# A change to a kernel

A Trainium2 kernel in Tile. Each change is traced through the code before it is run; then its result is given, and at the end why.

## The inputs

From the reference program:

~~~python
D_MODEL = 1024
BATCH = 1
SEQ = 1024
DEPTH = 1
ML_HEADS = 4
ML_HEAD_DIM = 256
ML_W = ML_HEADS * ML_HEAD_DIM
ML_CHUNK = 64
SC_W = D_MODEL
CONV_K = 3
SB_HEADS = 16
SB_HEAD_DIM = 64
SB_W = SB_HEADS * SB_HEAD_DIM
SB_BLOCK = 128
N_BRANCH = 3
D_FF = 4 * D_MODEL
EPS = 1e-6
SPLIT_SIZES = (ML_W, ML_W, ML_W, ML_W, ML_HEADS, ML_HEADS,
               SC_W, SC_W, SC_W,
               SB_W, SB_W, SB_W,
               D_MODEL, D_MODEL, D_MODEL)
N_IN = sum(SPLIT_SIZES)
kernel_name = "hybrid_mlstm_shortconv_stickbreaking_block"
_drawn_inputs = setup_inputs
def setup_inputs(seed: int = 0) -> dict:
    key = jax.random.key(seed)
    ks = jax.random.split(key, 16)
    nrm = jax.random.normal
    x = nrm(ks[0], (BATCH, SEQ, D_MODEL), jnp.float32)
    norm_mix_g = 1.0 + 0.02 * nrm(ks[1], (DEPTH, D_MODEL), jnp.float32)
    w_in = nrm(ks[2], (DEPTH, D_MODEL, N_IN), jnp.float32) * D_MODEL ** -0.5
    b_if = jnp.concatenate([
        0.1 * nrm(ks[3], (DEPTH, ML_HEADS), jnp.float32),
        jnp.linspace(3.0, 6.0, ML_HEADS, dtype=jnp.float32)[None, :]
        + 0.1 * nrm(ks[4], (DEPTH, ML_HEADS), jnp.float32)], axis=-1)
    ml_norm_g = 1.0 + 0.02 * nrm(ks[5], (DEPTH, ML_W), jnp.float32)
    conv_w = nrm(ks[6], (DEPTH, CONV_K, SC_W), jnp.float32) * CONV_K ** -0.5
    w_ml_proj = nrm(ks[7], (DEPTH, ML_W, D_MODEL), jnp.float32) * ML_W ** -0.5
    w_sc_proj = nrm(ks[8], (DEPTH, SC_W, D_MODEL), jnp.float32) * SC_W ** -0.5
    w_sb_proj = nrm(ks[9], (DEPTH, SB_W, D_MODEL), jnp.float32) * SB_W ** -0.5
    w_out = nrm(ks[10], (DEPTH, D_MODEL, D_MODEL), jnp.float32) * D_MODEL ** -0.5
    norm_mlp_g = 1.0 + 0.02 * nrm(ks[11], (DEPTH, D_MODEL), jnp.float32)
    w_up = nrm(ks[12], (DEPTH, D_MODEL, D_FF), jnp.float32) * D_MODEL ** -0.5
    w_down = nrm(ks[13], (DEPTH, D_FF, D_MODEL), jnp.float32) * D_FF ** -0.5
    norm_final_g = 1.0 + 0.02 * nrm(ks[14], (D_MODEL,), jnp.float32)
    return {"x": x, "norm_mix_g": norm_mix_g, "w_in": w_in, "b_if": b_if,
            "ml_norm_g": ml_norm_g, "conv_w": conv_w, "w_ml_proj": w_ml_proj,
            "w_sc_proj": w_sc_proj, "w_sb_proj": w_sb_proj, "w_out": w_out,
            "norm_mlp_g": norm_mlp_g, "w_up": w_up, "w_down": w_down,
            "norm_final_g": norm_final_g}
def setup_inputs(seed=0):
    import zlib
    import numpy as np
    out = dict(_drawn_inputs(seed))
    spreads = {}
    factors = {'ml_norm_g': 6.076, 'norm_mlp_g': 3.568, 'norm_final_g': 2.872}
    for name, (base, spread) in spreads.items():
        noise = np.random.default_rng([zlib.crc32(name.encode()), seed]).standard_normal(out[name].shape)
        drawn = base * np.exp(spread * noise) if base else spread * noise
        out[name] = __import__('jax').numpy.asarray(drawn.astype(out[name].dtype))
    for name, factor in factors.items():
        out[name] = (out[name] * factor).astype(out[name].dtype)
    return out
~~~

## The kernel

This version passes the check below. Parts that the changes do not touch are left out, as marked.

~~~python
from collections import deque
from contextlib import ExitStack
import concourse.bass as bass
import concourse.tile as tile
from concourse import mybir
from concourse.masks import make_identity
from concourse._compat import with_exitstack
F32 = mybir.dt.float32
F32R = mybir.dt.float32r
AF = mybir.ActivationFunctionType
ALU = mybir.AluOpType
PSUM = bass.MemoryType.PSUM
DRAM = bass.MemoryType.DRAM
P = 128
S = 1024
D = 1024
KO = D // P
FF = 4096
EPS = 1e-6
GW = 516
WW = 1056
WP = WW // 2
C_Q, C_K, C_V, C_O = 0, 1024, 2048, 3072
C_SCB, C_SCC, C_SCU = 4104, 5128, 6152
C_SBQ, C_SBK, C_SBV = 7176, 8200, 9224
C_GML, C_GSC, C_GSB = 10248, 11272, 12296
N_R, N_F = 64, 23
N_RAW, N_HI, N_LO, N_SM = 2, 5, 5, 160
GROUPS = ((0, 1), (2, 3), (4, 5, 6, 7))
AHEAD = 2000
NSC = 4
# ... lines 32 to 50 left out
):
    nc = tc.nc
    x, out = x[0], out[0]
    w_in, w_out, w_up, w_down = w_in[0], w_out[0], w_up[0], w_down[0]
    w_ml_proj, w_sc_proj, w_sb_proj = w_ml_proj[0], w_sc_proj[0], w_sb_proj[0]
    cp = ctx.enter_context(tc.tile_pool(name="cp", bufs=1))
    pp = ctx.enter_context(tc.tile_pool(name="pp", bufs=1, space=PSUM))
    dr = ctx.enter_context(tc.tile_pool(name="dr", bufs=1, space=DRAM))
    owner = {}
    class Ring:
        def __init__(self, tiles, tag):
            self.tag, self.tiles = tag, list(tiles)
            self.free = deque(tiles)
            for t in tiles:
                owner[id(t)] = self
        def get(self):
            assert self.free, self.tag
            return self.free.popleft()
        def carve(self, tag, n):
            return Ring([self.get() for _ in range(n)], tag)
        def absorb(self, *rings):
            for r in rings:
                for t in r.tiles:
                    owner[id(t)] = self
                self.free.extend(r.free)
    def free(*ts):
        for t in ts:
            owner[id(t)].free.append(t)
    def ring(pool, tag, n, shape, dt):
        return Ring([pool.tile(shape, dt, tag=f"{tag}{i}", name=f"{tag}{i}") for i in range(n)], tag)
    ring_r = ring(cp, "gr", N_R, [P, GW], F32R)
    ring_f = ring(cp, "gf", N_F, [P, GW], F32)
    ring_wr = ring(cp, "wr", N_RAW, [P, WW], F32)
# ... lines 84 to 87 left out
    def g(name):
        return rings[name].get()
    def plan(base, **counts):
        for n, c in counts.items():
            rings[n] = base.carve(n, c)
    def unplan(base, *names):
        base.absorb(*[rings.pop(n) for n in names])
    smalls = cp.tile([P, N_SM], F32, tag="smalls", name="smalls")
    small_at = [0]
    def small(n=1):
        o = small_at[0] if small_at[0] + n <= N_SM else 0
        small_at[0] = o + n
        return smalls[:, o:o + n]
    def f32(ap):
        return ap.bitcast(F32)
    mm = nc.tensor.matmul
    def mm3(ps, lh, ll, rh, rl, start, stop, chain=False):
        mm(ps, lh, rh, start=start, stop=False, skip_group_check=chain)
        mm(ps, lh, rl, start=False, stop=False, skip_group_check=chain)
        mm(ps, ll, rh, start=False, stop=stop, skip_group_check=chain)
    def split(hi, lo, src, scale=None):
        if scale is None:
            nc.scalar.activation(hi, src, AF.Copy)
            nc.vector.tensor_tensor(lo, src, f32(hi), ALU.subtract)
        else:
            nc.scalar.activation(hi, src, AF.Copy, scale=scale)
            nc.vector.scalar_tensor_tensor(lo, src, scale, f32(hi), ALU.mult, ALU.subtract)
    def load_split(src, k, parts):
        raw = ring_wr.get()
        n = k * src.shape[-1]
        dst = raw[:, :n]
        nc.sync.dma_start(dst if k == 1 else dst.rearrange("p (k c) -> p k c", k=k), src)
        w = n // len(parts)
        for i, (hi, lo) in enumerate(parts):
            split(hi[:, :w], lo[:, :w], raw[:, i * w:(i + 1) * w])
        free(raw)
    def load_w(w, k0, k, c0, n, kp):
        parts = [(ring_wh.get(), ring_wl.get()) for _ in range(k // kp)]
        load_split(w[k0 * P:(k0 + k) * P, c0:c0 + n].rearrange("(k p) c -> p k c", p=P), k, parts)
        return parts
# ... lines 128 to 142 left out
    def dense_ws(w, c0, rhs, evac):
        for _ in steps_ws(w, c0, rhs, evac):
            pass
    def steps_as(c0, n, evac, order=range(8), parts=None, need=None):
        for tt in order:
            yield need
# ... lines 149 to 161 left out
    def dense_as(*a, **k):
        for _ in steps_as(*a, **k):
            pass
    ident = cp.tile([P, P], F32, tag="ident", name="ident")
    make_identity(nc, ident)
    gmix = cp.tile([P, KO], F32, tag="gmix", name="gmix")
    gml = cp.tile([P, KO], F32, tag="gml", name="gml")
    cw = cp.tile([P, 3, KO], F32, tag="cw", name="cw")
    bif = cp.tile([P, 8], F32, tag="bif", name="bif")
    mhalf = cp.tile([P, 4], F32, tag="mhalf", name="mhalf")
    one_c = cp.tile([P, 1], F32, tag="one_c", name="one_c")
    nc.vector.memset(mhalf, -0.5)
    nc.vector.memset(one_c, 1.0)
    def rstd_of(dst, ssq, n, w=1):
        ms = small(4)
        nc.vector.tensor_scalar(ms[:, :w], ssq, 1.0 / n, EPS, ALU.mult, ALU.add)
        nc.gpsimd.tensor_tensor(dst, ms[:, :w], mhalf[:, :w], ALU.pow)
    plan(banks, tp=2)
    hT = [[None, None] for _ in range(KO)]
    xs = [None] * 8
    def load_x(tt):
        xs[tt] = [ring_f.get(), ring_f.get()]
        for c in range(2):
            eng = nc.scalar if c and tt == 0 else nc.sync
            eng.dma_start(xs[tt][c][:, :512], x[tt * P:(tt + 1) * P, c * 512:(c + 1) * 512])
# ... lines 187 to 200 left out
        for tt in grp:
# ... lines 202 to 229 left out
        for tt in grp:
            free(*xs[tt])
    yml_d = [dr.tile([P, S], F32, tag=f"yml{i}", name=f"yml{i}") for i in range(8)]
    ysc_d = [dr.tile([P, S], F32, tag=f"ysc{i}", name=f"ysc{i}") for i in range(8)]
    ysb_d = [dr.tile([P, S], F32, tag=f"ysb{i}", name=f"ysb{i}") for i in range(8)]
    mb_d = [dr.tile([4, 512], F32, tag=f"mb{i}", name=f"mb{i}") for i in range(2)]
    dec_d = dr.tile([4, 4], F32, tag="decd", name="decd")
    colq = cp.tile([P, 8, 4, 4], F32, tag="colq", name="colq")
    decb = cp.tile([P, 4, 4], F32, tag="decb", name="decb")
    gcol = cp.tile([P, 8, 8], F32, tag="gcol", name="gcol")
# ... lines 240 to 287 left out
        def ev_o(tt, ps):
            if tt % 2 == 0:
                st["e"][tt // 2] = g("e")
            e = st["e"][tt // 2][:, (tt % 2) * 256:(tt % 2 + 1) * 256]
            if h == 3:
                nc.vector.tensor_tensor(gcol[:, tt, :], ps[:, 256:264], bif, ALU.add)
            nc.vector.tensor_scalar(e, ps[:, 0:256], -1.0, 87.0, ALU.mult, ALU.min)
            nc.scalar.activation(e, e, AF.Exp)
# ... lines 296 to 298 left out
        def ev_q(j):
            def f(th, ps):
                hi, lo = g("q"), g("q")
                split(hi[:, :512], lo[:, :512], ps)
                st["q"][j][th] = (hi, lo)
            return f
        def ev_k(j):
            def f(th, ps):
                k = g("k32")
                hi, lo = g("k"), g("k")
                nc.scalar.activation(k[:, :512], ps, AF.Copy, scale=0.0625)
                split(hi[:, :512], lo[:, :512], k[:, :512])
                st["k"][j][th] = (hi, lo)
                st["k32"][j][th] = k
            return f
        def ev_v(tt, ps):
            v = g("v")
            split(v[:, 0:256], v[:, 258:514], ps[:, :256])
            nc.gpsimd.memset(f32(v[:, 256:257]), 1.0)
            nc.gpsimd.memset(f32(v[:, 257:258]), 0.0)
            nc.gpsimd.memset(f32(v[:, 514:516]), 0.0)
            st["v"][tt] = v
# ... lines 321 to 447 left out
        def ev(tt, ps):
            v = g("V")
            v4 = v[:, 0:512].rearrange("p (a b d) -> p a b d", a=2, b=4)
            p4 = ps[:, 0:256].rearrange("p (a b d) -> p a b d", a=2, b=2)
            split(v4[:, :, 0::3, :], v4[:, :, 1:3, :], p4)
            vt[tt] = v
        def whole(f):
            next(f)
            yield "V", 8
            yield from f
        return vt, whole(steps_as(C_SBV + j4 * 256, 256, ev, range(7, -1, -1)))
    def sb_qk(p):
        Q = [[None, None], [None, None]]
        T = [[None, None] for _ in range(4)]
        A, B, r = slice(0, 64), slice(64, 128), slice(0, 512)
        def cp(dst, src):
            nc.sync.dma_start(f32(dst), f32(src))
        def ev_q(th, ps):
            a, b, lo = g("Q"), g("Q"), g("Q")
            split(a[:, r], lo[:, r], ps)
            cp(b[B, r], lo[B, r])
            cp(b[A, r], a[B, r])
            cp(a[B, r], lo[A, r])
            free(lo)
            Q[0][th], Q[1][th] = a, b
        def ev_k(th, ps):
            t1, t2, t3, t4 = [g("T") for i in range(4)]
            split(t1[:, r], t3[:, r], ps)
            for s, d in ((t1, t2), (t3, t4)):
                cp(d[A, r], s[B, r])
                cp(d[B, r], s[B, r])
            for s in (t1, t3):
                cp(s[B, r], s[A, r])
            for i, t in enumerate((t1, t2, t3, t4)):
                T[i][th] = t
# ... lines 483 to 561 left out
    BANK = (0, 2, 0, 1, 0, 1, 0)
    FIRST = (True, True, False, True, False, False, False)
    ORDER = (0, 3, 2, 1, 4, 5, 6)
    def move(src, dst, n=None):
        ts = [src.free.popleft() for _ in range(len(src.free) if n is None else n)]
        for t in ts:
            owner[id(t)] = dst
        dst.tiles.extend(ts)
        dst.free.extend(ts)
        return ts
    def pool_tt(dst, a, b, op):
        nc.gpsimd.tensor_tensor(dst[:, :512], a[:, :512], b[:, :512], op)
    def left(get, a11, a12, a21, a22):
        s1, s2, s3, s4 = [get() for _ in range(4)]
        pool_tt(s1, a21, a22, ALU.add)
        pool_tt(s2, s1, a11, ALU.subtract)
        pool_tt(s3, a11, a21, ALU.subtract)
        pool_tt(s4, a12, s2, ALU.subtract)
        return (a11, a12, s2, s1, s3, s4, a22), (s1, s2, s3, s4)
    def right(get, b11, b12, b21, b22):
        t1, t2, t3, t4 = [get() for _ in range(4)]
        pool_tt(t1, b12, b11, ALU.subtract)
        pool_tt(t2, b22, t1, ALU.subtract)
        pool_tt(t3, b22, b12, ALU.subtract)
        pool_tt(t4, b21, t2, ALU.subtract)
        return (b11, b21, t2, t1, t3, b22, t4), (t1, t2, t3, t4)
    def blocks_load(w, c0, get):
        a = [[None, None], [None, None]]
        for k in range(2):
            for n in range(2):
                q = get()
                a[n][k] = q
                nc.sync.dma_start(q[:, :512].rearrange("p (k c) -> p k c", k=4),
                                  w[k * 512:(k + 1) * 512, c0 + n * P:c0 + (n + 1) * P]
                                  .rearrange("(k p) c -> p k c", p=P))
        return a
    def w_part(wts, src):
        wh, wl = wts.get(), wts.get()
        split(wh[:, :512], wl[:, :512], src[:, :512])
        return wh, wl
    t_d = [[dr.tile([P, 512], F32, tag=f"td{i}_{k}", name=f"td{i}_{k}") for k in range(4)] for i in range(4)]
    def sums_h(k, ring):
        b11, b12, b21, b22 = [ring.get() for _ in range(4)]
        for t, (hi, lo) in zip((b11, b12, b21, b22), (hT[k][0], hT[k][1], hT[4 + k][0], hT[4 + k][1])):
            pool_tt(t, f32(hi), f32(lo), ALU.add)
        for i, (d, p, q) in enumerate(((b11, b12, b11), (b12, b22, b12), (b22, b22, b11), (b21, b21, b22))):
            pool_tt(d, p, q, ALU.subtract)
            nc.sync.dma_start(t_d[i][k], d[:, :512])
        free(b11, b12, b21, b22)
    def sc_unit(ct):
        cs, zs = [None, None], [None, None]
        def ev_c(th, ps):
            cs[th] = g("sc")
            nc.scalar.activation(cs[th][:, :512], ps, AF.Copy)
        def ev_u(th, ps):
            z = g("sc")
            zs[th] = z
            if th == 0:
                nc.gpsimd.memset(z[:, 0:2], 0.0)
            else:
                nc.gpsimd.tensor_copy(z[:, 0:2], zs[0][:, 512:514])
            nc.vector.tensor_tensor(z[:, 2:514], cs[th][:, :512], ps, ALU.mult)
            t = cs[th]
            nc.vector.tensor_scalar(t[:, :512], z[:, 2:514], cw[:, 2, ct:ct + 1], None, ALU.mult)
            nc.vector.scalar_tensor_tensor(t[:, :512], z[:, 1:513], cw[:, 1, ct:ct + 1], t[:, :512], ALU.mult, ALU.add)
            nc.vector.scalar_tensor_tensor(t[:, :512], z[:, 0:512], cw[:, 0, ct:ct + 1], t[:, :512], ALU.mult, ALU.add)
            if th == 1:
                free(*zs)
        def ev_b(th, ps):
            t = cs[th]
            nc.vector.tensor_tensor(t[:, :512], t[:, :512], ps, ALU.mult)
            nc.sync.dma_start(ysc_d[ct][:, th * 512:(th + 1) * 512], t[:, :512])
            free(t)
        return [(C_SCC + ct * P, ev_c), (C_SCU + ct * P, ev_u), (C_SCB + ct * P, ev_b)]
    def free_all(a):
        for r in a:
            for hl in r:
                free(*hl)
    merged = [[None, None] for _ in range(KO)]
    mhl = [[None, None] for _ in range(KO)]
    sg_d = [[[dr.tile([P, 512], F32, tag=f"sg{b}_{i}_{t}", name=f"sg{b}_{i}_{t}") for t in range(2)] for i in range(KO)]
            for b in range(3)]
    plan(banks, acc=2, z=2, av=2)
    plan(ring_r, q=8, k=8, v=8, ph=4, ks=2, C=2)
    plan(ring_f, e=4, k32=4, nmb=2, C32=1, ft=8, sc=4)
    for h in (3, 0, 1, 2):
        st = ml_proj(h)
        with tc.high_priority(offset=AHEAD):
            ml_attn(h, st)
        sums_h(h, rings["sc"])
    unplan(ring_r, "q", "k", "v", "ph", "ks", "C")
    unplan(ring_f, "e", "k32", "nmb", "C32", "ft")
    plan(ring_r, Q=6, T=10, V=8, ah=8)
    plan(ring_f, u=6, be=10, yo=2, avt=1)
    conv = [u for ct in range(NSC) for u in sc_unit(ct)]
    fill = []
    def step():
        for f in fill:
            if (f[1] is None or len(rings[f[1][0]].free) >= f[1][1]) and len(ring_wh.free) >= f[2]:
                f[1] = next(f[0], False)
                f[2] = f[3]
                if f[1] is False:
                    fill.remove(f)
                return True
        return False
    def add(*gens, parts=2, later=0):
        for f in gens:
            fill.append([f, next(f), parts, later])
    def chain(units):
        for c0, ev in units:
            yield from steps_ws(w_in, c0, hT, ev)
    def gate_block(ct):
        def ev_g(th, ps):
            t = g("sc")
            nc.scalar.activation(t[:, :512], ps, AF.Sigmoid)
            nc.sync.dma_start(sg_d[0][ct][th], t[:, :512])
            free(t)
        return [(C_GML + ct * P, ev_g)]
    def apply(p, G, hh, ga, vt):
        while [f for f in fill if f[0] is vgen[id(vt)]]:
            assert step()
        yo = yos.pop() if hh else g("yo")
        yo = sb_av(p, G, hh, ga, vt, yo)
        if hh == 0:
            yos.append(yo)
        elif p % 2 == 1:
            free(vt[2 * G + 1], vt[2 * G])
    yos = []
    vt, gv = sb_v(0)
    vgen = {id(vt): gv}
    Q, T, gq, gk = sb_qk(0)
    add(gk, gq)
    add(gv, parts=4)
    late = None
    for p in range(8):
        while step():
            pass
        assert not [f for f in fill if f[0] is not gv]
        add(later=2, *[chain(conv[len(conv) * p // 8:len(conv) * (p + 1) // 8] + (gate_block(0) + gate_block(1) if p == 7 else []))])
# ... lines 701 to 731 left out
    for i, d in ((3, 0), (2, 2), (4, 1), (6, 3)):
        hB[i] = []
        for k in range(4):
# ... lines 735 to 738 left out
            hB[i].append((hi, lo))
    quarters = Ring([t[:, o:o + 512] for t in ring_wr.tiles for o in (0, 528)], "q")
    own_q = move(ring_f, quarters, 4)
    wts = Ring(ring_wh.tiles + ring_wl.tiles, "wts")
    for k in range(4):
        free(*hT[k][1])
    own_w = move(ring_r, wts)
    def unit(c0, off=0, last=None):
        a = blocks_load(w_in, c0, quarters.get)
        parts, made = left(ring_f.get, a[0][0], a[0][1], a[1][0], a[1][1])
        bank = [None] * 3
        s = {}
        o = slice(off, off + 512)
        for i in ORDER:
            wh, wl = w_part(wts, parts[i])
            if FIRST[i]:
                bank[BANK[i]] = g("p")
            ps = bank[BANK[i]]
            for k in range(4):
                ks = slice(k * P, (k + 1) * P)
                rh, rl = hB[i][k]
                mm3(ps, wh[:, ks], wl[:, ks], rh[:, :512], rl[:, :512], FIRST[i] and k == 0, k == 3, True)
            free(wh, wl)
            if i in (0, 2, 3):
                s[i] = ring_f.get()
                nc.scalar.activation(s[i][:, o], ps, AF.Copy)
            elif i == 6:
                s[6] = ring_f.get()
                nc.scalar.activation(s[6][:, o], ps, last or AF.Copy)
                free(ps)
            else:
                j = {1: 0, 4: 3, 5: 2}[i]
                nc.vector.tensor_tensor(s[j][:, o], s[j][:, o], ps, ALU.add)
                if i != 4:
                    free(ps)
        free(*made, *[q for r in a for q in r])
        return [[s[0], s[2]], [s[6], s[3]]]
    def conv_units(ct):
        cs = unit(C_SCC + ct * P, 2)
        us = unit(C_SCU + ct * P)
        for n in range(2):
            for th in range(2):
                z, t = cs[n][th], us[n][th][:, :512]
                if th == 0:
                    nc.gpsimd.memset(z[:, 0:2], 0.0)
                else:
                    nc.gpsimd.tensor_copy(z[:, 0:2], cs[n][0][:, 512:514])
                nc.vector.tensor_tensor(z[:, 2:514], z[:, 2:514], t, ALU.mult)
                nc.vector.tensor_scalar(t, z[:, 2:514], cw[:, 2, ct + n:ct + n + 1], None, ALU.mult)
                nc.vector.scalar_tensor_tensor(t, z[:, 1:513], cw[:, 1, ct + n:ct + n + 1], t, ALU.mult, ALU.add)
                nc.vector.scalar_tensor_tensor(t, z[:, 0:512], cw[:, 0, ct + n:ct + n + 1], t, ALU.mult, ALU.add)
            free(*cs[n])
        bs = unit(C_SCB + ct * P)
        for n in range(2):
            for th in range(2):
                t = bs[n][th][:, :512]
                nc.gpsimd.tensor_tensor(t, t, us[n][th][:, :512], ALU.mult)
                nc.sync.dma_start(ysc_d[ct + n][:, th * 512:(th + 1) * 512], t)
            free(*us[n], *bs[n])
    for ct in range(NSC, KO, 2):
        conv_units(ct)
    for b, c0 in enumerate((C_GML, C_GSC, C_GSB)):
        for ct in range(2 if b == 0 else 0, KO, 2):
            sg = unit(c0 + ct * P, 0, AF.Sigmoid)
            for n, th in ((0, 0), (1, 1), (0, 1), (1, 0)):
                v = sg[n][th][:, :512]
                if (n, th) != (1, 0):
                    nc.scalar.activation(v, v, AF.Sigmoid)
                nc.sync.dma_start(sg_d[b][ct + n][th], v)
            free(*sg[0], *sg[1])
    for i in ORDER:
        for hl in hB[i]:
            free(*hl)
    for t in own_w:
        wts.free.remove(t)
        owner[id(t)] = ring_r
        ring_r.free.append(t)
    for t in own_q:
        quarters.free.remove(t)
        owner[id(t)] = ring_f
        ring_f.free.append(t)
    ring_wh = Ring(ring_wh.tiles, "wh")
    ring_wl = Ring(ring_wl.tiles, "wl")
    unplan(banks, "p")
    plan(banks, acc=6, tp=2)
    def branch(b, w, yd):
        y = []
        for ko in range(KO):
            y.append([(ring_r.get(), ring_r.get()) for _ in range(2)])
            for th in range(2):
                hi, lo = y[ko][th]
                nc.sync.dma_start(f32(lo[:, :512]), yd[ko][:, th * 512:(th + 1) * 512])
                nc.scalar.activation(hi[:, :512], f32(lo[:, :512]), AF.Copy)
                nc.vector.tensor_tensor(lo[:, :512], f32(lo[:, :512]), f32(hi[:, :512]), ALU.subtract)
        for ct in range(KO):
            sg = [ring_f.get() for _ in range(2)]
            for th in range(2):
                nc.sync.dma_start(sg[th][:, :512], sg_d[b][ct][th])
            def ev_p(th, ps):
                s = sg[th][:, :512]
                nc.vector.tensor_tensor(s, s, ps, ALU.mult)
                if b == 0:
                    merged[ct][th] = sg[th]
                    return
                m = merged[ct][th][:, :512]
                nc.vector.tensor_tensor(m, m, s, ALU.add)
                free(sg[th])
            dense_ws(w, ct * P, y, ev_p)
        free_all(y)
    branch(0, w_ml_proj, yml_d)
    branch(1, w_sc_proj, ysc_d)
    branch(2, w_sb_proj, ysb_d)
    def load_rows(w, r0):
        res = [(g("wd"), g("wd")) for _ in range(2)]
        load_split(w[r0:r0 + P, :], 1, res)
        return res
    x1_d = [[dr.tile([P, 512], F32, tag=f"x1{i}_{c}", name=f"x1{i}_{c}") for c in range(2)] for i in range(8)]
    WHOLE = (0, 1, 6)
    gd = [[[dr.tile([P, 2, 2, 256], F32, tag=f"gd{j}_{i}_{h}", name=f"gd{j}_{i}_{h}") for h in range(1 if i in WHOLE else 2)]
           for i in range(7)] for j in range(FF // 512)]
    gmlp = cp.tile([P, KO], F32, tag="gmlp", name="gmlp")
    ssq = gcol[:, :, 0:2]
    rs2 = gcol[:, :, 4]
    nc.sync.dma_start(gmlp, norm_mlp_g[0].rearrange("(k p) -> p k", p=P))
    plan(ring_r, mh=32, wd=32)
    wo = []
    for ko in range(KO):
        for th in range(2):
            hi, lo = g("mh"), g("mh")
            m = merged[ko][th]
            split(hi[:, :512], lo[:, :512], m[:, :512])
            free(m)
            mhl[ko][th] = (hi, lo)
        if ko > 0:
            wo.append(load_rows(w_out, (ko - 1) * P))
    wo.append(load_rows(w_out, D - P))
    quarters = Ring([t[:, o:o + 512] for t in ring_wr.tiles for o in (0, 528)], "q")
    wts = Ring(ring_wh.tiles + ring_wl.tiles, "wts")
    def operand(ring, srcs):
        hl = [(ring.get(), ring.get()) for _ in srcs]
        for (hi, lo), src in zip(hl, srcs):
            split(hi[:, :512], lo[:, :512], src[:, :512])
        return hl
    h2 = [[None] * KO for _ in range(2)]
    hB = [None] * 7
    t1 = [None] * 4
    def sums23(o, eng):
        for k in range(4):
            eng.tensor_tensor(t1[k][:, o], h2[1][4 + k][:, o], t1[k][:, o], ALU.subtract)
        for k in range(4):
            eng.tensor_tensor(h2[1][k][:, o], h2[1][4 + k][:, o], h2[1][k][:, o], ALU.subtract)
    for c in range(2):
        for tt in range(8):
            th, tl = divmod(tt, 4)
            sl = slice(tl * P, (tl + 1) * P)
            if tl == 0:
                for k in range(4):
                    h2[th][c * 4 + k] = ring_f.get()
            xt = ring_f.get()
            nc.sync.dma_start(xt[:, :512], x[tt * P:(tt + 1) * P, c * 512:(c + 1) * 512])
            ps = g("acc")
            for ko in range(KO):
                lh, ll = mhl[ko][th]
                rh, rl = wo[ko][c]
                mm3(ps, lh[:, sl], ll[:, sl], rh[:, :512], rl[:, :512], ko == 0, ko == KO - 1)
            nc.vector.tensor_tensor(xt[:, :512], xt[:, :512], ps, ALU.add)
            nc.scalar.dma_start(x1_d[tt][c], xt[:, :512])
            pt = g("tp")
            for k in range(4):
                nc.tensor.transpose(pt[:, k * P:(k + 1) * P], xt[:, k * P:(k + 1) * P], ident)
            for k in range(4):
                nc.scalar.activation(h2[th][c * 4 + k][:, sl], pt[:, k * P:(k + 1) * P], AF.Copy,
                                     scale=gmlp[:, c * 4 + k:c * 4 + k + 1])
            free(pt)
            nc.scalar.activation(ps, xt[:, :512], AF.Square, accum_out=ssq[:, tt, c:c + 1])
            free(ps, xt)
            if c == 1 and tt == 3:
                for ko in range(KO):
                    free(*mhl[ko][0])
                hB[1] = operand(rings["mh"], h2[0][4:])
            if c == 1 and tt in (5, 6):
                sums23(slice(0, 256) if tt == 5 else slice(256, 384), nc.gpsimd)
            if c == 1 and tl == 0 and th == 0:
                ua = blocks_load(w_up, 0, quarters.get)
                ul = left(ring_f.get, ua[0][0], ua[0][1], ua[1][0], ua[1][1])
                first = [w_part(wts, ul[0][i]) for i in range(5)]
                free(*ua[0], ua[1][0], *ul[1][:3])
        if c == 0:
# ... lines 927 to 929 left out
            for k in range(4):
                t1[k] = ring_f.get()
                pool_tt(t1[k], h2[1][k], h2[0][k], ALU.subtract)
                free(h2[0][k])
            hB[3] = operand(rings["wd"], t1)
    for ko in range(KO):
        free(*wo[ko][1], *mhl[ko][1])
    unplan(ring_r, "mh", "wd")
    def up_operand(i):
        if i == 2:
            sums23(slice(384, 512), nc.vector)
            hB[2] = operand(ring_r, t1)
        elif i == 4:
            hB[4] = operand(ring_r, h2[1][:4])
            free(*h2[1][:4])
        elif i == 5:
            hB[5] = operand(ring_r, h2[1][4:])
            free(*h2[1][4:])
        elif i == 6:
            t4 = h2[0][4:]
            for k in range(4):
                pool_tt(t4[k], t4[k], t1[k], ALU.subtract)
            free(*t1)
            hB[6] = operand(ring_r, t4)
            free(*t4)
    unplan(banks, "acc", "tp")
    plan(banks, p=8)
    def up_tail(u, s):
        parts, made = left(ring_f.get, s[0], s[6], s[2], s[3])
        for i in (0, 1, 6, 3, 2, 4, 5):
            d = [t[:, :, u % 2, :] for t in gd[u // 2][i]]
            v = parts[i][:, :512]
            if i in WHOLE:
                nc.sync.dma_start(d[0], v.rearrange("p (a c) -> p a c", a=2))
                continue
            hi, lo = gts.get(), gts.get()
            split(hi[:, :512], lo[:, :512], v)
            for dd, t in zip(d, (hi, lo)):
                nc.sync.dma_start(dd, f32(t[:, :512]).rearrange("p (a c) -> p a c", a=2))
            free(hi, lo)
        free(*made, *s.values())
    NU = FF // 256
    for u in range(NU):
        if u == 0:
            a, (parts, made) = ua, ul
        else:
            a = blocks_load(w_up, 2 * u * P, quarters.get)
            parts, made = left(ring_f.get, a[0][0], a[0][1], a[1][0], a[1][1])
        bank = [None] * 3
        s = {}
        for i in (0, 3, 1, 2, 4, 5, 6) if u == 0 else ORDER:
            wh, wl = first[i] if u == 0 and i < 5 else w_part(wts, parts[i])
            if hB[i] is None:
                up_operand(i)
            if FIRST[i]:
                bank[BANK[i]] = g("p")
            ps = bank[BANK[i]]
            for k in range(4):
                ks = slice(k * P, (k + 1) * P)
                rh, rl = hB[i][k]
                mm3(ps, wh[:, ks], wl[:, ks], rh[:, :512], rl[:, :512], FIRST[i] and k == 0, k == 3, True)
            free(wh, wl)
            if i in (0, 2, 3):
                s[i] = ring_f.get()
                nc.scalar.activation(s[i][:, :512], ps, AF.Copy)
            elif i == 6:
                s[6] = ring_f.get()
                nc.scalar.activation(s[6][:, :512], ps, AF.Relu)
                free(ps)
            else:
                j = {1: 0, 4: 3, 5: 2}[i]
                nc.vector.tensor_tensor(s[j][:, :512], s[j][:, :512], ps, ALU.add)
                if i != 4:
                    free(ps)
            if i in (1, 4, 5, 6):
                v = s[{1: 0, 4: 3, 5: 2, 6: 6}[i]][:, :512]
                if i != 6:
                    nc.scalar.activation(v, v, AF.Relu)
                nc.scalar.activation(v, v, AF.Square)
        if u == 0:
            free(made[3], a[1][1])
            own_q = move(ring_f, quarters, 6)
            gts = Ring([], "gts")
            move(ring_r, gts, 6)
            move(ring_r, wts)
        else:
            free(*made, *[q for r in a for q in r])
        if u == NU // 2:
            for tt in range(8):
                ss = small()
                nc.vector.tensor_tensor(ss, ssq[:, tt, 0:1], ssq[:, tt, 1:2], ALU.add)
                rs = small()
                rstd_of(rs, ss, D)
                nc.vector.tensor_tensor(rs2[:, tt:tt + 1], rs, rs, ALU.mult)
        if u < NU - 1:
            up_tail(u, s)
    for t in own_q:
        quarters.tiles.remove(t)
        quarters.free.remove(t)
        owner[id(t)] = ring_f
        ring_f.free.append(t)
    for i in ORDER:
        for hl in hB[i]:
            free(*hl)
    move(ring_r, wts)
    x1 = {}
    def finish(tt):
        sq = small(2)
        for c in range(2):
            scr = ring_f.get()
            nc.scalar.activation(scr[:, :512], x1[tt, c][:, :512], AF.Square, accum_out=sq[:, c:c + 1])
            free(scr)
        ss = small()
        nc.vector.tensor_tensor(ss, sq[:, 0:1], sq[:, 1:2], ALU.add)
        rs = small()
        rstd_of(rs, ss, D)
        for c in range(2):
            v = x1[tt, c][:, :512]
            if c == 0 or tt in (6, 7):
                nc.vector.scalar_tensor_tensor(v, v, rs, gf[c][:, :512], ALU.mult, ALU.mult)
            else:
                nc.scalar.activation(v, v, AF.Copy, scale=rs)
                nc.gpsimd.tensor_tensor(v, v, gf[c][:, :512], ALU.mult)
            (nc.scalar if tt == 7 and c else nc.sync).dma_start(out[tt * P:(tt + 1) * P, c * 512:(c + 1) * 512], v)
    NJ = FF // 512
    def down_raw(j, k):
        if j == 0 and k == 1:
            b = [[ring_f.get(), ring_f.get()] for _ in range(2)]
            for r in range(2):
                f0 = (j * 4 + k * 2 + r) * P
                for c in range(2):
                    nc.sync.dma_start(b[r][c][:, :512], w_down[f0:f0 + P, c * 512:(c + 1) * 512])
            return b, [t for r in b for t in r]
        raw = [ring_wr.get(), ring_wr.get()]
        for r in range(2):
            f0 = (j * 4 + k * 2 + r) * P
            nc.sync.dma_start(raw[r][:, :1024], w_down[f0:f0 + P, :])
        return [[raw[r][:, c * 512:(c + 1) * 512] for c in range(2)] for r in range(2)], raw
    def down_left(j, tp, i):
        hi, lo = wts.get(), wts.get()
        src = [t[:, tp].rearrange("p k c -> p (k c)") for t in gd[j][i]]
        if i in WHOLE:
            nc.sync.dma_start(f32(lo[:, :512]), src[0])
            nc.scalar.activation(hi[:, :512], f32(lo[:, :512]), AF.Copy)
            nc.vector.tensor_tensor(lo[:, :512], f32(lo[:, :512]), f32(hi[:, :512]), ALU.subtract)
        else:
            nc.sync.dma_start(f32(hi[:, :512]), src[0])
            nc.sync.dma_start(f32(lo[:, :512]), src[1])
        return hi, lo
    for j in range(NJ):
        wB = [[None, None] for _ in range(7)]
        gl = [None] * 7
        if j == 0:
            blocks, held = [], []
            for k in range(2):
                b, raw = down_raw(j, k)
                parts, made = right(ring_f.get, b[0][0], b[0][1], b[1][0], b[1][1])
                blocks.append(parts)
                held += [*raw, *made]
            for i in ORDER:
                gl[i] = down_left(j, 0, i)
                for k in range(2):
                    wB[i][k] = w_part(wts, blocks[k][i])
            free(*held)
        else:
            for k in range(2):
                b, raw = down_raw(j, k)
                parts, made = right(ring_f.get, b[0][0], b[0][1], b[1][0], b[1][1])
                for i in range(7):
                    wB[i][k] = w_part(wts, parts[i])
                free(*raw, *made)
        if j == NJ - 1:
            gf = [ring_f.get() for _ in range(2)]
            for c in range(2):
                nc.sync.dma_start(gf[c][:, :512], norm_final_g.unsqueeze(0)[:, c * 512:(c + 1) * 512].broadcast_to([P, 512]))
        for tp in range(2):
            if j or tp:
                for i in ORDER:
                    gl[i] = down_left(j, tp, i)
            bank = [[None] * 3 for _ in range(2)]
            for i in ORDER:
                for t in range(2):
                    if FIRST[i]:
                        bank[t][BANK[i]] = g("p")
                    ps = bank[t][BANK[i]]
                    for k in range(2):
                        o = slice(k * 256 + t * P, k * 256 + (t + 1) * P)
                        rh, rl = wB[i][k]
                        mm3(ps, gl[i][0][:, o], gl[i][1][:, o], rh[:, :512], rl[:, :512], FIRST[i] and k == 0, k == 1, True)
                    tl = tp * 2 + t
                    tt, c = ((tl, 0), (tl, 0), (tl, 1), (4 + tl, 1), (4 + tl, 1), (tl, 1), (4 + tl, 0))[i]
                    r2 = rs2[:, tt:tt + 1]
                    if (tt, c) not in x1:
                        x1[tt, c] = ring_f.get()
                        nc.scalar.activation(x1[tt, c][:, :512], ps, AF.Copy, scale=r2)
                    elif i in (0, 3):
                        sn = ring_f.get()
                        acc = x1[tt, c][:, :512]
                        nc.scalar.activation(sn[:, :512], ps, AF.Copy, scale=r2)
                        nc.gpsimd.tensor_tensor(acc, acc, sn[:, :512], ALU.add)
                        free(sn)
                    else:
                        acc = x1[tt, c][:, :512]
                        nc.vector.scalar_tensor_tensor(acc, ps, r2, acc, ALU.mult, ALU.add)
                    if i in (1, 5, 6):
                        free(ps)
                    if 1 <= j <= 4 and i == 2 * (j - 1) % 7:
                        xr = ring_f.get()
                        v = (tl + 4 * (j // 3), j % 2)
                        nc.sync.dma_start(xr[:, :512], x1_d[v[0]][v[1]])
                        acc = x1[v][:, :512]
                        nc.gpsimd.tensor_tensor(acc, acc, xr[:, :512], ALU.add)
                        free(xr)
                    if j == NJ - 1 and i in (5, 6):
                        finish(tl if i == 5 else 4 + tl)
                free(*gl[i])
            if j == 0 and tp == 0:
                up_tail(NU - 1, s)
                move(gts, wts)
        for i in ORDER:
            free(*wB[i][0], *wB[i][1])
_INS = ["x", "norm_mix_g", "w_in", "b_if", "ml_norm_g", "conv_w", "w_ml_proj", "w_sc_proj",
        "w_sb_proj", "w_out", "norm_mlp_g", "w_up", "w_down", "norm_final_g"]
_OUTS = [((1, 1024, 1024), "float32")]
def kernel(**inputs):
    import numpy as _np
    import concourse.bacc as _bacc
    import concourse.tile as _tile
    from concourse import mybir as _mybir
    from concourse.bass_utils import run_bass_kernel_spmd as _run
    nc = _bacc.Bacc("TRN2", target_bir_lowering=False, num_devices=1)
    arrays, args = {}, []
    for name in _INS:
        a = _np.ascontiguousarray(inputs[name])
        arrays[f"in_{name}_dram"] = a
        args.append(nc.dram_tensor(f"in_{name}_dram", a.shape, _mybir.dt.from_np(a.dtype), kind="ExternalInput").ap())
    for i, (shape, dtype) in enumerate(_OUTS):
        dt = _mybir.dt.from_np(_np.dtype(dtype))
        args.append(nc.dram_tensor(f"out_{i}_dram", shape, dt, kind="ExternalOutput").ap())
    with _tile.TileContext(nc, schedule_with_timeline_sim=True) as tc:
        hybrid_block_kernel(tc, *args)
    r = _run(nc, [arrays], core_ids=[0])
    got = tuple(r.results[0][f"out_{i}_dram"] for i in range(len(_OUTS)))
    return got[0]
~~~

## The check

Each version is built for the chip and then run in the instruction-level simulator with its race detector on. The run must end, and the outputs must be finite and agree with the reference within bounds. A version can fail by a data race, a semaphore race, a deadlock, NaN or inf, wrong values, a read of memory that it has not written, or a refusal by the build. The simulator fills memory that was never written with NaN and refuses most reads of bytes that still belong to an earlier tile. Tile gives a tile its slot at its first write; tiles of one tag take their slots in the order in which the code first writes them, while other ready work may be reordered; a deadlock over slots is found when the kernel is built.

## Change 1, to the kernel above

~~~diff
--- before.py
+++ after.py
@@ -633,6 +633,19 @@
             nc.sync.dma_start(ysc_d[ct][:, th * 512:(th + 1) * 512], t[:, :512])
             free(t)
         return [(C_SCC + ct * P, ev_c), (C_SCU + ct * P, ev_u), (C_SCB + ct * P, ev_b)]
+    NJ = FF // 512
+    wt_d = [[[dr.tile([P, 512], F32, tag=f"wt{i}_{j}_{k}", name=f"wt{i}_{j}_{k}") for k in range(2)] for j in range(NJ)]
+            for i in range(4)]
+    def sums_down(j, k):
+        b11, b12, b21, b22 = [ring_f.get() for _ in range(4)]
+        for r, row in enumerate(((b11, b12), (b21, b22))):
+            f0 = (j * 4 + k * 2 + r) * P
+            for c in range(2):
+                nc.sync.dma_start(row[c][:, :512], w_down[f0:f0 + P, c * 512:(c + 1) * 512])
+        for i, (d, p, q) in enumerate(((b11, b12, b11), (b12, b22, b12), (b22, b22, b11), (b21, b21, b22))):
+            pool_tt(d, p, q, ALU.subtract)
+            nc.sync.dma_start(wt_d[i][j][k], d[:, :512])
+        free(b11, b12, b21, b22)
     def free_all(a):
         for r in a:
             for hl in r:
@@ -797,6 +810,7 @@
             free(*us[n], *bs[n])
     for ct in range(NSC, KO, 2):
         conv_units(ct)
+    todo = [(j, k) for j in range(NJ) for k in range(2)]
     for b, c0 in enumerate((C_GML, C_GSC, C_GSB)):
         for ct in range(2 if b == 0 else 0, KO, 2):
             sg = unit(c0 + ct * P, 0, AF.Sigmoid)
@@ -806,6 +820,9 @@
                     nc.scalar.activation(v, v, AF.Sigmoid)
                 nc.sync.dma_start(sg_d[b][ct + n][th], v)
             free(*sg[0], *sg[1])
+            for _ in range(2 if len(todo) > 8 else 1):
+                if todo:
+                    sums_down(*todo.pop(0))
     for i in ORDER:
         for hl in hB[i]:
             free(*hl)
@@ -853,9 +870,7 @@
         load_split(w[r0:r0 + P, :], 1, res)
         return res
     x1_d = [[dr.tile([P, 512], F32, tag=f"x1{i}_{c}", name=f"x1{i}_{c}") for c in range(2)] for i in range(8)]
-    WHOLE = (0, 1, 6)
-    gd = [[[dr.tile([P, 2, 2, 256], F32, tag=f"gd{j}_{i}_{h}", name=f"gd{j}_{i}_{h}") for h in range(1 if i in WHOLE else 2)]
-           for i in range(7)] for j in range(FF // 512)]
+    gd = [[dr.tile([P, 2, 2, 256], F32, tag=f"gd{j}_{i}", name=f"gd{j}_{i}") for i in range(7)] for j in range(NJ)]
     gmlp = cp.tile([P, KO], F32, tag="gmlp", name="gmlp")
     ssq = gcol[:, :, 0:2]
     rs2 = gcol[:, :, 4]
@@ -957,16 +972,7 @@
     def up_tail(u, s):
         parts, made = left(ring_f.get, s[0], s[6], s[2], s[3])
         for i in (0, 1, 6, 3, 2, 4, 5):
-            d = [t[:, :, u % 2, :] for t in gd[u // 2][i]]
-            v = parts[i][:, :512]
-            if i in WHOLE:
-                nc.sync.dma_start(d[0], v.rearrange("p (a c) -> p a c", a=2))
-                continue
-            hi, lo = gts.get(), gts.get()
-            split(hi[:, :512], lo[:, :512], v)
-            for dd, t in zip(d, (hi, lo)):
-                nc.sync.dma_start(dd, f32(t[:, :512]).rearrange("p (a c) -> p a c", a=2))
-            free(hi, lo)
+            nc.sync.dma_start(gd[u // 2][i][:, :, u % 2, :], parts[i][:, :512].rearrange("p (a c) -> p a c", a=2))
         free(*made, *s.values())
     NU = FF // 256
     for u in range(NU):
@@ -1009,8 +1015,6 @@
         if u == 0:
             free(made[3], a[1][1])
             own_q = move(ring_f, quarters, 6)
-            gts = Ring([], "gts")
-            move(ring_r, gts, 6)
             move(ring_r, wts)
         else:
             free(*made, *[q for r in a for q in r])
@@ -1021,10 +1025,8 @@
                 rs = small()
                 rstd_of(rs, ss, D)
                 nc.vector.tensor_tensor(rs2[:, tt:tt + 1], rs, rs, ALU.mult)
-        if u < NU - 1:
-            up_tail(u, s)
-    for t in own_q:
-        quarters.tiles.remove(t)
+        up_tail(u, s)
+    for t in own_q[:4]:
         quarters.free.remove(t)
         owner[id(t)] = ring_f
         ring_f.free.append(t)
@@ -1051,103 +1053,77 @@
                 nc.scalar.activation(v, v, AF.Copy, scale=rs)
                 nc.gpsimd.tensor_tensor(v, v, gf[c][:, :512], ALU.mult)
             (nc.scalar if tt == 7 and c else nc.sync).dma_start(out[tt * P:(tt + 1) * P, c * 512:(c + 1) * 512], v)
-    NJ = FF // 512
-    def down_raw(j, k):
-        if j == 0 and k == 1:
-            b = [[ring_f.get(), ring_f.get()] for _ in range(2)]
-            for r in range(2):
-                f0 = (j * 4 + k * 2 + r) * P
-                for c in range(2):
-                    nc.sync.dma_start(b[r][c][:, :512], w_down[f0:f0 + P, c * 512:(c + 1) * 512])
-            return b, [t for r in b for t in r]
-        raw = [ring_wr.get(), ring_wr.get()]
-        for r in range(2):
-            f0 = (j * 4 + k * 2 + r) * P
-            nc.sync.dma_start(raw[r][:, :1024], w_down[f0:f0 + P, :])
-        return [[raw[r][:, c * 512:(c + 1) * 512] for c in range(2)] for r in range(2)], raw
+    def down_right(j, k, i):
+        q = quarters.get()
+        if i in (0, 1, 5):
+            f0 = (j * 4 + k * 2 + (i > 0)) * P
+            c = 512 if i == 5 else 0
+            nc.sync.dma_start(q[:, :512], w_down[f0:f0 + P, c:c + 512])
+        else:
+            nc.sync.dma_start(q[:, :512], wt_d[{3: 0, 4: 1, 2: 2, 6: 3}[i]][j][k])
+        hl = w_part(wts, q)
+        free(q)
+        return hl
     def down_left(j, tp, i):
         hi, lo = wts.get(), wts.get()
-        src = [t[:, tp].rearrange("p k c -> p (k c)") for t in gd[j][i]]
-        if i in WHOLE:
-            nc.sync.dma_start(f32(lo[:, :512]), src[0])
-            nc.scalar.activation(hi[:, :512], f32(lo[:, :512]), AF.Copy)
-            nc.vector.tensor_tensor(lo[:, :512], f32(lo[:, :512]), f32(hi[:, :512]), ALU.subtract)
-        else:
-            nc.sync.dma_start(f32(hi[:, :512]), src[0])
-            nc.sync.dma_start(f32(lo[:, :512]), src[1])
+        nc.sync.dma_start(f32(lo[:, :512]), gd[j][i][:, tp].rearrange("p k c -> p (k c)"))
+        nc.scalar.activation(hi[:, :512], f32(lo[:, :512]), AF.Copy)
+        nc.vector.tensor_tensor(lo[:, :512], f32(lo[:, :512]), f32(hi[:, :512]), ALU.subtract)
         return hi, lo
-    for j in range(NJ):
-        wB = [[None, None] for _ in range(7)]
-        gl = [None] * 7
-        if j == 0:
-            blocks, held = [], []
-            for k in range(2):
-                b, raw = down_raw(j, k)
-                parts, made = right(ring_f.get, b[0][0], b[0][1], b[1][0], b[1][1])
-                blocks.append(parts)
-                held += [*raw, *made]
-            for i in ORDER:
-                gl[i] = down_left(j, 0, i)
-                for k in range(2):
-                    wB[i][k] = w_part(wts, blocks[k][i])
-            free(*held)
-        else:
-            for k in range(2):
-                b, raw = down_raw(j, k)
-                parts, made = right(ring_f.get, b[0][0], b[0][1], b[1][0], b[1][1])
-                for i in range(7):
-                    wB[i][k] = w_part(wts, parts[i])
-                free(*raw, *made)
-        if j == NJ - 1:
-            gf = [ring_f.get() for _ in range(2)]
-            for c in range(2):
-                nc.sync.dma_start(gf[c][:, :512], norm_final_g.unsqueeze(0)[:, c * 512:(c + 1) * 512].broadcast_to([P, 512]))
-        for tp in range(2):
-            if j or tp:
-                for i in ORDER:
-                    gl[i] = down_left(j, tp, i)
-            bank = [[None] * 3 for _ in range(2)]
-            for i in ORDER:
-                for t in range(2):
-                    if FIRST[i]:
-                        bank[t][BANK[i]] = g("p")
-                    ps = bank[t][BANK[i]]
-                    for k in range(2):
-                        o = slice(k * 256 + t * P, k * 256 + (t + 1) * P)
-                        rh, rl = wB[i][k]
-                        mm3(ps, gl[i][0][:, o], gl[i][1][:, o], rh[:, :512], rl[:, :512], FIRST[i] and k == 0, k == 1, True)
-                    tl = tp * 2 + t
-                    tt, c = ((tl, 0), (tl, 0), (tl, 1), (4 + tl, 1), (4 + tl, 1), (tl, 1), (4 + tl, 0))[i]
-                    r2 = rs2[:, tt:tt + 1]
+    def down_step(ps, i, j, t, gl, wB):
+        tp, tt = divmod(t, 2)
+        for k in range(2):
+            o = slice(k * 256 + tt * P, k * 256 + (tt + 1) * P)
+            mm3(ps, gl[tp][0][:, o], gl[tp][1][:, o], wB[k][0][:, :512], wB[k][1][:, :512],
+                i in (0, 1, 3) and j == 0 and k == 0, j == NJ - 1 and k == 1, True)
+    def down_take(ps, i, t):
+        tt, c = ((t, 0), (t, 0), (t, 1), (4 + t, 1), (4 + t, 1), (t, 1), (4 + t, 0))[i]
+        acc = x1[tt, c][:, :512]
+        nc.vector.scalar_tensor_tensor(acc, ps, rs2[:, tt:tt + 1], acc, ALU.mult, ALU.add)
+        if i in (1, 5, 6):
+            free(ps)
+        if i in (5, 6):
+            ready.append(tt)
+    gf = [ring_f.get() for _ in range(2)]
+    for c in range(2):
+        nc.sync.dma_start(gf[c][:, :512], norm_final_g.unsqueeze(0)[:, c * 512:(c + 1) * 512].broadcast_to([P, 512]))
+    ready = []
+    bank0 = bank1 = None
+    for i in (0, 1, 2, 3, 5, 4, 6):
+        if i in (0, 1, 3):
+            new = [g("p") for _ in range(4)]
+            if i == 0:
+                bank0 = new
+            else:
+                bank1 = new
+        bank = bank1 if i in (1, 3, 5) else bank0
+        ops = []
+        for j in range(NJ):
+            wB = [down_right(j, k, i) for k in range(2)]
+            gl = [down_left(j, tp, i) for tp in range(2)]
+            if j == 2:
+                for t in range(4):
+                    tt, c = ((t, 0), (t, 0), (t, 1), (4 + t, 1), (4 + t, 1), (t, 1), (4 + t, 0))[i]
                     if (tt, c) not in x1:
                         x1[tt, c] = ring_f.get()
-                        nc.scalar.activation(x1[tt, c][:, :512], ps, AF.Copy, scale=r2)
-                    elif i in (0, 3):
-                        sn = ring_f.get()
-                        acc = x1[tt, c][:, :512]
-                        nc.scalar.activation(sn[:, :512], ps, AF.Copy, scale=r2)
-                        nc.gpsimd.tensor_tensor(acc, acc, sn[:, :512], ALU.add)
-                        free(sn)
-                    else:
-                        acc = x1[tt, c][:, :512]
-                        nc.vector.scalar_tensor_tensor(acc, ps, r2, acc, ALU.mult, ALU.add)
-                    if i in (1, 5, 6):
-                        free(ps)
-                    if 1 <= j <= 4 and i == 2 * (j - 1) % 7:
-                        xr = ring_f.get()
-                        v = (tl + 4 * (j // 3), j % 2)
-                        nc.sync.dma_start(xr[:, :512], x1_d[v[0]][v[1]])
-                        acc = x1[v][:, :512]
-                        nc.gpsimd.tensor_tensor(acc, acc, xr[:, :512], ALU.add)
-                        free(xr)
-                    if j == NJ - 1 and i in (5, 6):
-                        finish(tl if i == 5 else 4 + tl)
-                free(*gl[i])
-            if j == 0 and tp == 0:
-                up_tail(NU - 1, s)
-                move(gts, wts)
-        for i in ORDER:
-            free(*wB[i][0], *wB[i][1])
+                        nc.sync.dma_start(x1[tt, c][:, :512], x1_d[tt][c])
+            if i < 6:
+                for t in range(4):
+                    down_step(bank[t], i, j, t, gl, wB)
+                free(*[a for hl in wB + gl for a in hl])
+            else:
+                ops.append((wB, gl))
+        for t in range(4):
+            if i == 6:
+                for j in range(NJ):
+                    wB, gl = ops[j]
+                    down_step(bank[t], i, j, t, gl, wB)
+            down_take(bank[t], i, t)
+            if i == 6:
+                finish(ready.pop())
+        if i == 5:
+            while ready:
+                finish(ready.pop(0))
 _INS = ["x", "norm_mix_g", "w_in", "b_if", "ml_norm_g", "conv_w", "w_ml_proj", "w_sc_proj",
         "w_sb_proj", "w_out", "norm_mlp_g", "w_up", "w_down", "norm_final_g"]
 _OUTS = [((1, 1024, 1024), "float32")]
~~~

### Trace

1. Hunks in order, with what each touches.
- `NJ` is hoisted. `wt_d` adds 64 DRAM tiles `[P, 512]`, tags `wt{i}_{j}_{k}`. `sums_down` takes four `ring_f` tiles, loads `w_down` and stores four differences.
- `todo` lists the (j, k) pairs.
- The gate loop calls `sums_down` once or twice per trip.
- `gd` becomes one DRAM tile per (j, i), with no hi/lo pair.
- `up_tail` stores `parts[i]` whole. The `gts` ring disappears.
- `up_tail(u, s)` now runs for every u, and only `own_q[:4]` goes back to `ring_f`.
- The down projection runs product by product (i outer, j inner), with `down_right`, `down_step`, `down_take`, eight `p` banks and x1 loaded from `x1_d`.

2. `sums_down` algebra. The tuple list gives b11 := b12-b11 (t1), b12 := b22-b12 (t3), b22 := b22-t1 (t2), b21 := b21-t2 (t4). These land in `wt_d[0..3]` as t1, t3, t2, t4. `right` orders its parts (b11, b21, t2, t1, t3, b22, t4), so the lookup `{3: 0, 4: 1, 2: 2, 6: 3}` picks t1, t3, t2, t4 correctly. Rows reach (7*4+1*2+1)*128 = 3968, plus 128 gives 4096, inside `w_down`. The operands of `pool_tt` are fp32 SBUF tiles on GpSimd, which the Trainium skill allows (GpSimd cannot access PSUM, and none of these tiles is there).

3. Raw blocks in `down_right`. i=0 reads row block r=0, column 0 (b11). i=1 reads r=1, column 0 (b21). i=5 reads r=1, column 512 (b22). All match `right`'s inputs.

4. Who writes each `wt_d[i][j][k]` before it is read? The only writer is `sums_down`, and the only caller is the gate loop's `sums_down(*todo.pop(0))`. `todo` starts with 8*2 = 16 pairs, (0,0) to (7,1). The trips are `range(2 if b == 0 else 0, KO, 2)` with KO = 8: for b=0, ct = 2, 4, 6, three trips; for b=1, four; for b=2, four. That makes 11 trips.

5. The drain by hand. The count `2 if len(todo) > 8 else 1` is evaluated once per trip.
- Trip 1: 16 > 8, two popped, 14 left.
- Trip 2: 12 left. Trip 3: 10 left.
- Trip 4: 10 > 8, two popped, 8 left.
- Trip 5: 8 > 8 is false, one popped, 7 left.
- Trips 6 to 11: 6, 5, 4, 3, 2, 1 left.
Four trips of two plus seven of one make 15 calls. The pair (7, 1) stays in `todo`.

6. Is the last pair drained elsewhere? After the loop come `for i in ORDER: for hl in hB[i]`, the ring returns, `branch` and the up phase. No printed line names `todo` or `sums_down` again. The offset between the old and new numbering is 17 both right after this hunk and at the next hunk (853 to 870), so no added line hides between them. The left-out regions cannot add a call in this change.

7. Is that pair read? Yes. For i=2, the j loop reaches 7: `wB = [down_right(j, k, i) for k in range(2)]` runs `down_right(7, 1, 2)`. Since 2 is not in (0, 1, 5), it issues `nc.sync.dma_start(q[:, :512], wt_d[2][7][1])`. The tile `wt2_7_1` has no writer at all. The same holds for i = 3, 4, 6 with `wt_d[0]`, `wt_d[1]`, `wt_d[3]` at [7][1]. i=0 and i=1 take raw `w_down`, so the first such read in program order is at i=2. No scheduling order can supply the bytes. Were the read let through, the fill is NaN and would reach `split`, the matmul and x1.

8. `ring_f` room for `sums_down`. After `free(*sg[0], *sg[1])` every tile of the unit is back. A unit holds four `made` and four `s`, so at least eight were available before, and four are wanted. It closes.

9. Banks. `plan(banks, p=8)`; up frees its banks at i=1, 5, 6. Down takes four at i=0 and four at i=1, frees the latter in `down_take` for i=1, and retakes four at i=3. The peak is eight. Starts occur only at j=0, k=0 for i in (0, 1, 3), one output tile per bank, so the PSUM page's warning about `first_mm` clearing another group's bits in the whole bank is met: nothing else is open in that bank.

10. Order (0, 1, 2, 3, 5, 4, 6). bank0 accumulates m0, m2, m4, m6; bank1 holds m1, then m3+m5. m3 is taken alone into (4+t, 1) before i=5 adds m5. Rows 0 to 3 finish after i=5 with columns 0 (i=0, 1) and 1 (i=2, 5) done. Rows 4 to 7 finish at i=6, after i=4. Each x1 tile is loaded once at j=2 from `x1_d`, before `down_take` adds to it. The algebra holds.

11. Rings in down. `ring_f` has 23-6+4 = 21 tiles; x1 needs 16, `gf` two, `scr` one. `wts` holds 10+64 = 74; i=6 holds 8*8 = 64 at once. The `quarters` ring keeps six. These close, as does the whole-tile `gd` path: `down_left` loads lo, rounds hi, subtracts in place.

12. Weighing. One fault is found, certain on every schedule: fifteen of sixteen (j, k) pairs are prepared, and the fifteenth is (7, 0). The first read of `wt2_7_1` takes a DRAM tile nobody wrote. The expected form is a refused or flagged read of unwritten memory; NaN in an output would be the consequence if it were not caught at the read.

Verdict before the run: it reads memory that it has not written, or goes out of bounds (chance of passing: 3 in 100).

### Result

The version produced NaN or inf.

~~~text
NonfiniteError: wt2_7_1_475 has 65536 nan elements, 100%
~~~

## Trying a fix

Step 5 finds the fault. In `wt2_7_1_475`, 2, 7 and 1 are i, j and k of `wt{i}_{j}_{k}`, so it is `wt_d[2][7][1]`. Its 65536 elements are [128, 512], and 100% NaN fits a tile with no writer. Pair (7, 1) needs a sixteenth call.

~~~diff
--- before.py
+++ after.py
@@ -821,5 +821,5 @@
                 nc.sync.dma_start(sg_d[b][ct + n][th], v)
             free(*sg[0], *sg[1])
-            for _ in range(2 if len(todo) > 8 else 1):
+            for _ in range(2 if len(todo) > 7 else 1):
                 if todo:
                     sums_down(*todo.pop(0))
~~~

With `> 7` the fifth trip also pops two, so `todo` goes 16, 14, 12, 10, 8, 6 and then down by one to 0 in the six remaining trips: 10 + 6 = 16 calls, the last for (7, 1). Each call still borrows four `ring_f` tiles and returns them before the next. The remaining risk is a fault in the new down projection that the NaN hid; its banks and rings count out, so passing is likely. Chance of passing: 90 in 100.

The patched version passed the check.

The pass confirms that sixteen calls of `sums_down` write every `wt_d` tile before `down_right` loads it, and it bears out the forecast's ring and bank counts in the simulator; the patched version was not run on a chip. The patch cures the fault: it writes the missing data and gives up no part of the change. `todo` is drained at one printed place only, so no other line needs mending.

## Why change 1 failed

The deciding rule, that memory must be written before it is read, is stated with the check. Before the change, the down loop itself loaded `w_down` for each j and k and formed the differences with `right` just ahead of `w_part`, so no separate count of loop trips had to match the number of pairs. A chip would be harmed: by the code, products 2, 3, 4 and 6 would use whatever those DRAM bytes held (not run).

The trace in hindsight. The cause was reached: steps 4 to 7 decided it, and their counts hold on recount. Step 12 is off only in the form: "The expected form is a refused or flagged read of unwritten memory"; the message instead reports NaN elements in the DRAM tile. Step 8 infers `ring_f` room at the gate loop from the eight tiles that a unit already holds there, as part of the preceding `ring_f` planning is left out. The patched version makes one more `sums_down` call than the failing one, so that room, the banks of steps 9 and 10 and the rings of step 11 are supported by its pass in the simulator.

To carry over. When work is moved into another loop as a drained list, run the length of the list through every trip of that loop and confirm that each entry is taken before the first read of what that entry produces.
